# A change to a kernel

A Trainium2 kernel in Tile. Each change is traced through the code before it is run; then its result is given, and at the end why.

## The inputs

From the reference program:

~~~python
D_MODEL = 2048
BATCH = 1
SEQ = 512
DEPTH = 1
M_HEADS = 4
M_DQK = 128
M_DV = 256
M_CHUNK = 128
GATE_CAP = 15.0
A_HEADS = 8
A_DH = 64
A_DV = 2 * A_DH
Q_BLOCK = 128
ROPE_THETA = 10000.0
D_FF = -(-8 * D_MODEL // (3 * 256)) * 256
N_BRANCH = 2
EPS = 1e-6
M_WIDTH = M_HEADS * M_DV
A_WIDTH = A_HEADS * A_DV
SPLIT_SIZES = (M_HEADS * M_DQK, M_HEADS * M_DQK, M_WIDTH, M_WIDTH, 4 * M_HEADS,
               A_HEADS * 2 * A_DH, A_HEADS * 2 * A_DH, A_WIDTH, N_BRANCH * D_MODEL)
D_IN = sum(SPLIT_SIZES)
IN_OFFSETS = tuple(int(o) for o in np.cumsum(SPLIT_SIZES)[:-1])
kernel_name = 'hybrid_mlstm_diffattn_encoder'
_first_inputs = setup_inputs
_narrow_inputs = setup_inputs
~~~

The reference program's inputs, by name, type and shape:

~~~text
x: float32 [1, 512, 2048]
norm1_w: float32 [1, 2048]
w_in: float32 [1, 2048, 10256]
b_igate: float32 [1, 2, 4]
b_fgate: float32 [1, 2, 4]
b_branch_gate: float32 [1, 4096]
mlstm_norm_w: float32 [1, 1024]
lam_q1: float32 [1, 64]
lam_k1: float32 [1, 64]
lam_q2: float32 [1, 64]
lam_k2: float32 [1, 64]
attn_norm_w: float32 [1, 128]
w_branch_m: float32 [1, 1024, 2048]
w_branch_a: float32 [1, 1024, 2048]
w_out: float32 [1, 2048, 2048]
norm2_w: float32 [1, 2048]
w_ffn_in: float32 [1, 2048, 11264]
w_ffn_out: float32 [1, 5632, 2048]
final_norm_w: float32 [2048]
~~~

## The kernel

This version passes the check below.

~~~python
import math
from contextlib import ExitStack
import numpy as np
import concourse.bacc as bacc
import concourse.bass as bass
import concourse.tile as tile
from concourse import mybir
from concourse.bass_utils import run_bass_kernel_spmd
from concourse.masks import make_identity
F32 = mybir.dt.float32
F32R = mybir.dt.float32r
AF = mybir.ActivationFunctionType
ALU = mybir.AluOpType
AX = mybir.AxisListType
PSUM = bass.MemoryType.PSUM
DRAM = bass.MemoryType.DRAM
P = 128
S = 512
NT = S // P
D = 2048
KD = D // P
DFF = 5632
NFF = DFF // P
NSEG = 11
FPS = NFF // NSEG
AH = 8
ADH = 64
ADV = 128
MH = 4
MDK = 128
MDV = 256
MW = MH * MDV
AW = AH * ADV
EPS = 1e-6
CAP = 15.0
LAM_INIT = 0.8 - 0.6 * math.exp(-0.3 * 0)
O_MQ, O_MK, O_MV, O_MO, O_MG = 0, 512, 1024, 2048, 3072
O_AQ, O_AK, O_AV, O_GT = 3088, 4112, 5136, 6160
def _pack(w, cols, kt):
    w = w[:, cols]
    n = w.shape[0] // (kt * P)
    return np.ascontiguousarray(
        w.reshape(n, kt, P, w.shape[1]).transpose(0, 2, 1, 3).reshape(n, P, kt * w.shape[1]))
def _cols(*spans):
    return np.concatenate([np.arange(a, a + n) for a, n in spans])
def pack_inputs(inp):
    f = {k: np.asarray(v) for k, v in inp.items()}
    w_in = f["w_in"][0]
    a = {}
    x = f["x"][0]
    a["x"] = np.ascontiguousarray(x.reshape(NT, P, D))
    a["xT"] = np.ascontiguousarray(x.T.reshape(KD, P, S))
    def stack(w, spans, kt):
        return np.concatenate([_pack(w, _cols(*s), kt) for s in spans])
    a["w_aqk"] = stack(w_in, [[(O_AQ + h * 128, 128), (O_AK + h * 128, 128)] for h in range(AH)], 4)
    a["w_av"] = stack(w_in, [[(O_AV + p * 256, 256)] for p in range(AH // 2)], 4)
    a["w_mv0"] = stack(w_in, [[(O_MV, 256), (O_MG, 16)]], 4)
    a["w_mv"] = stack(w_in, [[(O_MV + h * 256, 256)] for h in range(1, MH)], 4)
    a["w_mqk"] = stack(w_in, [[(O_MQ + h * 128, 128), (O_MK + h * 128, 128)] for h in range(MH)], 4)
    a["w_mo"] = stack(w_in, [[(O_MO + h * 256, 256)] for h in range(MH)], 4)
    a["w_gm"] = stack(w_in, [[(O_GT + c * 256, 256)] for c in range(8)], 4)
    a["w_ga"] = stack(w_in, [[(O_GT + D + c * 256, 256)] for c in range(8)], 4)
    a["w_bm"] = stack(f["w_branch_m"][0], [[(c * 256, 256)] for c in range(8)], 4)
    a["w_ba"] = stack(f["w_branch_a"][0], [[(c * 256, 256)] for c in range(8)], 4)
    a["w_out"] = stack(f["w_out"][0], [[(c * 512, 512)] for c in range(4)], 2)
    a["w_ffi"] = stack(f["w_ffn_in"][0], [[(j * P, P), (DFF + j * P, P)] for j in range(NFF)], 4)
    wo = f["w_ffn_out"][0].reshape(NSEG, FPS // 2, 2, P, 4, 512)
    a["w_ffo"] = np.ascontiguousarray(
        wo.transpose(0, 4, 1, 3, 2, 5).reshape(NSEG * 4 * (FPS // 2), P, 1024))
    def col(v, n):
        return np.ascontiguousarray(v.reshape(n, P).T)
    a["n1w"] = col(f["norm1_w"][0], KD)
    a["n2w"] = col(f["norm2_w"][0], KD)
    a["bbr"] = col(f["b_branch_gate"][0], 2 * KD)
    a["mnw"] = col(f["mlstm_norm_w"][0], MW // P)
    a["anw"] = col(f["attn_norm_w"][0], 1)
    a["fnw"] = np.ascontiguousarray(f["final_norm_w"].reshape(1, D))
    gb = np.stack([f["b_igate"][0], f["b_fgate"][0]], axis=1)
    a["gbias"] = np.ascontiguousarray(gb.reshape(1, 16))
    a["lam"] = np.concatenate(
        [f[n][0] for n in ("lam_q1", "lam_k1", "lam_q2", "lam_k2")]).reshape(1, 256)
    inv = np.float32(10000.0) ** (-np.arange(0, ADH, 2, dtype=np.float32) / np.float32(ADH))
    ang = np.arange(S, dtype=np.float32)[:, None] * inv[None, :].astype(np.float32)
    c, s = np.cos(ang).T.astype(np.float32), np.sin(ang).T.astype(np.float32)
    a["cosr"] = np.ascontiguousarray(np.concatenate([c, c, c, c]))
    a["sinr"] = np.ascontiguousarray(np.concatenate([-s, s, -s, s]))
    return a
def build(ctx, tc, a, out):
    nc = tc.nc
    V, A, G, T = nc.vector, nc.scalar, nc.gpsimd, nc.tensor
    const = ctx.enter_context(tc.tile_pool(name="const", bufs=1))
    small = ctx.enter_context(tc.tile_pool(name="small", bufs=4))
    wpool = ctx.enter_context(tc.tile_pool(name="wpool", bufs=3))
    xpool = ctx.enter_context(tc.tile_pool(name="xpool", bufs=32))
    tpool = ctx.enter_context(tc.tile_pool(name="tpool", bufs=39))
    ppool = ctx.enter_context(tc.tile_pool(name="ppool", bufs=4))
    pspool = ctx.enter_context(tc.tile_pool(name="pspool", bufs=8, space=PSUM))
    dpool = ctx.enter_context(tc.tile_pool(name="dpool", bufs=1, space=DRAM))
    def ps(name):
        return pspool.tile([P, 512], F32, tag="ps", name=name)
    def t_(name, dt=F32, shape=(P, 512)):
        return tpool.tile(list(shape), dt, tag="t", name=name)
    def x_(name, dt=F32):
        return xpool.tile([P, 512], dt, tag="x", name=name)
    def sm(name, n, tag=None, bufs=None):
        return small.tile([P, n], F32, tag=tag or name, name=name, bufs=bufs)
    PAIRS = ((0, 0), (0, 1), (1, 0))
    def mm3(dst, lhs, rhs, first, last, skip=False):
        for i, (l, r) in enumerate(PAIRS):
            T.matmul(dst, lhs[l], rhs[r], start=first and i == 0, stop=last and i == 2,
                     skip_group_check=skip)
    def split(src, hi, lo):
        A.copy(hi, src)
        V.tensor_tensor(lo, src, hi.bitcast(F32), ALU.subtract)
    chunks, pieces, raws, ready = [], [], [], []
    AHEAD = 2
    n2 = FPS // 2
    def chunk(name, srcs, kt, cols, body):
        first = len(pieces)
        pieces.extend((f"{name}_{i}", s_, kt, cols) for i, s_ in enumerate(srcs))
        chunks.append((name, body(name, iter(range(first, first + len(srcs))))))
    def load(n):
        while len(raws) <= min(n, len(pieces) - 1):
            name, src, kt, cols = pieces[len(raws)]
            raw = wpool.tile([P, kt * cols], F32, tag="raw", name=f"raw_{name}")
            nc.sync.dma_start(raw, src)
            raws.append(raw)
    def issue(n):
        load(n)
        while len(ready) <= min(n, len(pieces) - 1):
            name, src, kt, cols = pieces[len(ready)]
            raw = raws[len(ready)]
            raws[len(ready)] = None
            if name.startswith(LAST):
                ready.append(hold(raw, name))
                continue
            hi = wpool.tile([P, kt * cols], F32R, tag="hi", name=f"whi_{name}")
            lo = wpool.tile([P, kt * cols], F32R, tag="lo", name=f"wlo_{name}")
            split(raw, hi, lo)
            ready.append(tuple(w.rearrange("p (k c) -> p k c", k=kt) for w in (hi, lo)))
    LAST = f"fo{NSEG - 1}_"
    def hold(raw, name):
        w = [], []
        for k in range(2):
            al = x_ if int(name.split("_")[-1]) < 2 * n2 else t_
            hh, ll = al(f"h_{name}_{k}", F32R), al(f"l_{name}_{k}", F32R)
            split(raw[:, k * 512:(k + 1) * 512], hh, ll)
            w[0].append(hh)
            w[1].append(ll)
        return w
    def take(it):
        n = next(it)
        issue(n + (AHEAD if n < len(pieces) - 12 else 12))
        w = ready[n]
        ready[n] = None
        return w
    done, tasks, clock = set(), [], [0]
    def later(ns, fn):
        tasks.append((clock[0] + ns, fn))
        tasks.sort(key=lambda t: t[0])
    def tick(ns):
        clock[0] += ns
        while tasks and tasks[0][0] <= clock[0]:
            tasks.pop(0)[1]()
    def advance(ns):
        while ns > 0 and chunks:
            name, body = chunks[0]
            step = next(body, None)
            if step is None:
                chunks.pop(0)
                done.add(name)
            else:
                ns -= step
                tick(step)
    def until(ready_):
        while not ready_():
            advance(1)
    def upto(name):
        while name not in done:
            advance(1)
    MM = 216
    def proj_a(name, it, act, nk, post, mid=None):
        blk = [ps(f"{name}_b{b}") for b in range(2)]
        for g in range(nk // 4):
            w = take(it)
            for k in range(4):
                kk = g * 4 + k
                for b in range(2):
                    sl = slice(b * P, (b + 1) * P)
                    mm3(blk[b], [w[0][:, k, sl], w[1][:, k, sl]], act[kk], kk == 0, kk == nk - 1)
                yield 6 * MM
            if mid:
                mid(g)
        post(blk)
    def proj_b(name, it, mg, post):
        if mg:
            banks = [ps(f"{name}_p{t}") for t in range(NT)]
            view = [banks[t][:, :272] for t in range(NT)]
        else:
            banks = [ps(f"{name}_p{t}") for t in range(2)]
            view = [banks[t // 2][:, (t % 2) * 256:(t % 2) * 256 + 256] for t in range(NT)]
        for g in range(4):
            w = take(it)
            for k in range(4):
                kk = g * 4 + k
                for t in range(NT):
                    sl = slice(t * P, (t + 1) * P)
                    mm3(view[t], [xs[kk][0][:, sl], xs[kk][1][:, sl]], [w[0][:, k], w[1][:, k]],
                        kk == 0 and (mg or t % 2 == 0), kk == KD - 1, skip=not mg)
                yield 6 * MM
        post(view)
    def proj_n(name, it, act, nk, post, mid=None):
        acc = [ps(f"{name}_{t}") for t in range(NT)]
        for g in range(nk // 2):
            w = take(it)
            for k in range(2):
                kk = g * 2 + k
                for t in range(NT):
                    sl = slice(t * P, (t + 1) * P)
                    mm3(acc[t], [act[kk][0][:, sl], act[kk][1][:, sl]], [w[0][:, k], w[1][:, k]],
                        kk == 0, kk == nk - 1)
                yield 12 * MM
            if mid:
                mid(g)
        post(acc)
    ident = const.tile([P, P], F32, name="ident")
    make_identity(nc, ident)
    ones = const.tile([P, P], F32, name="ones")
    G.memset(ones, 1.0)
    zero = const.tile([P, P], F32, name="zero")
    G.memset(zero, 0.0)
    mhalf = const.tile([P, 16], F32, name="mhalf")
    G.memset(mhalf, -0.5)
    maskf = const.tile([P, P], F32, name="maskf")
    maskb = const.tile([P, P], F32, name="maskb")
    G.affine_select(out=maskf, in_=zero, pattern=[[1, P]], base=0, channel_multiplier=-1,
                    compare_op=ALU.is_ge, fill=-1e30)
    G.affine_select(out=maskb, in_=zero, pattern=[[-1, P]], base=0, channel_multiplier=1,
                    compare_op=ALU.is_ge, fill=-1e30)
    def cload(name, n, bcast=False):
        t = const.tile([P, n], F32, name=f"c_{name}")
        G.dma_start(t, a[name].broadcast_to([P, n]) if bcast else a[name])
        return t
    def pow_rstd(dst, ss, n, width):
        m = sm("pw_in", 16)
        V.tensor_scalar(m[:, :width], ss, 1.0 / n, EPS, ALU.mult, ALU.add)
        G.tensor_tensor(dst, m[:, :width], mhalf[:, :width], ALU.pow)
    def bc_rows(cols, name):
        p = ps(name)
        for t in range(NT):
            dg = small.tile([P, P], F32, tag="diag", name=f"{name}_d{t}", bufs=2)
            V.tensor_scalar(dg, ident, cols[:, t:t + 1], None, ALU.mult)
            T.matmul(p[:, t * P:(t + 1) * P], ones, dg, start=True, stop=True)
        return p
    xs, q, vals, sig, mqk, mval, has, hms = [], {}, {}, {}, {}, {}, [], []
    mixs, h2s, fg = [], [None] * KD, {}
    rstd1 = const.tile([P, NT], F32, name="rstd1")
    env = {}
    def rope(p, name, scale, key):
        t = t_(f"{name}_t")
        A.copy(t, p)
        sw = t_(f"{name}_sw")
        for c in range(2):
            b = c * 64
            G.dma_start(sw[b:b + 32], t[b + 32:b + 64])
            G.dma_start(sw[b + 32:b + 64], t[b:b + 32])
        def rest():
            V.tensor_tensor(t, t, env["cosr"], ALU.mult)
            V.tensor_tensor(sw, sw, env["sinr"], ALU.mult)
            V.tensor_tensor(t, t, sw, ALU.add)
            hc = [t_(f"{name}_h{c}", F32R) for c in range(2)]
            l = t_(f"{name}_l", F32R)
            for c in range(2):
                own, oth = slice(c * 64, c * 64 + 64), slice(64 - c * 64, 128 - c * 64)
                scaled_split(t[own], scale, hc[c][own], l[own])
                G.dma_start(hc[c][oth], l[own] if key[1] == 0 else hc[c][own])
            later(5000, lambda: q.__setitem__(key, (hc, l)))
        later(14000 if key[0] == 0 else 9000, rest)
    def qk_chunk(h):
        def post(b):
            rope(b[0], f"q{h}", ADH ** -0.5, (h, 0))
            rope(b[1], f"k{h}", 1.0, (h, 1))
        chunk(f"aqk{h}", [a["w_aqk"][h * 4 + i] for i in range(4)], 4, 256,
              lambda n, it: proj_a(n, it, xs, KD, post))
    def scaled_split(src, scale, hi, lo):
        A.activation(hi, src, AF.Copy, scale=scale)
        V.scalar_tensor_tensor(lo, src, scale, hi.bitcast(F32), ALU.mult, ALU.subtract)
    def v_chunk(p):
        def post(view):
            h = [t_(f"av{p}_h{i}", F32R) for i in range(2)]
            l = [t_(f"av{p}_l{i}", F32R) for i in range(2)]
            for t in range(NT):
                sl = slice((t % 2) * 256, (t % 2) * 256 + 256)
                scaled_split(view[t], rstd1[:, t:t + 1], h[t // 2][:, sl], l[t // 2][:, sl])
            vals[p] = (h, l)
        chunk(f"av{p}", [a["w_av"][p * 4 + i] for i in range(4)], 4, 256,
              lambda n, it: proj_b(n, it, False, post))
    def sig_chunk(key, w, c, bias=None, off=0):
        def post(b):
            for i in range(2):
                t = t_(f"{key}{c}_t{i}")
                V.tensor_tensor(t, b[i], env["rbc"], ALU.mult)
                if bias is None:
                    A.activation(t, t, AF.Sigmoid)
                else:
                    A.activation(t, t, AF.Sigmoid, bias=bias[:, off + 2 * c + i:off + 2 * c + i + 1])
                sig[key, 2 * c + i] = t
        chunk(f"{key}{c}", [a[w][c * 4 + i] for i in range(4)], 4, 256,
              lambda n, it: proj_a(n, it, xs, KD, post))
    def ba_chunk(c):
        def post(b):
            for i in range(2):
                k = 2 * c + i
                s_ = sig.pop(("ga", k))
                V.tensor_tensor(s_, b[i], s_, ALU.mult)
                G.dma_start(env["mixa"][k], s_)
        chunk(f"ba{c}", [a["w_ba"][c * 2 + i] for i in range(2)], 4, 256,
              lambda n, it: proj_a(n, it, has, AW // P, post))
    def bm_chunk(c):
        def post(b):
            for i in range(2):
                k = 2 * c + i
                ma = t_(f"mixa{k}")
                G.dma_start(ma, env["mixa"][k])
                s_ = sig.pop(("gm", k))
                V.tensor_tensor(s_, b[i], s_, ALU.mult)
                V.tensor_tensor(ma, ma, s_, ALU.add)
                hh, ll = x_(f"mixh{k}", F32R), x_(f"mixl{k}", F32R)
                split(ma, hh, ll)
                mixs.append((hh, ll))
        chunk(f"bm{c}", [a["w_bm"][c * 2 + i] for i in range(2)], 4, 256,
              lambda n, it: proj_a(n, it, hms, MW // P, post))
    def mqk_chunk(h):
        def post(b):
            r = []
            for i, sc in ((0, 1.0), (1, MDK ** -0.5)):
                t = t_(f"mqk{h}_t{i}")
                V.scalar_tensor_tensor(t, b[i], sc, env["rbc"], ALU.mult, ALU.mult)
                hh, ll = t_(f"mqk{h}_h{i}", F32R), t_(f"mqk{h}_l{i}", F32R)
                split(t, hh, ll)
                r.append((hh, ll))
            mqk[h] = r
        chunk(f"mqk{h}", [a["w_mqk"][h * 4 + i] for i in range(4)], 4, 256,
              lambda n, it: proj_a(n, it, xs, KD, post))
    def mv_chunk(h):
        def post(view):
            vh = ppool.tile([P, NT, 258], F32R, tag="p", name=f"mvh{h}")
            vl = ppool.tile([P, NT, 258], F32R, tag="p", name=f"mvl{h}")
            if h == 0:
                gate_inputs(view)
            V.tensor_copy(vh[:, :, 256:258], ones[:, 0:8].rearrange("p (t c) -> p t c", c=2))
            V.tensor_copy(vl[:, :, 256:258], zero[:, 0:8].rearrange("p (t c) -> p t c", c=2))
            for t in range(NT):
                scaled_split(view[t][:, :256], rstd1[:, t:t + 1], vh[:, t, 0:256], vl[:, t, 0:256])
            mval[h] = (vh, vl)
        if h == 0:
            chunk("mv0", [a["w_mv0"][i] for i in range(4)], 4, 272,
                  lambda n, it: proj_b(n, it, True, post))
        else:
            chunk(f"mv{h}", [a["w_mv"][(h - 1) * 4 + i] for i in range(4)], 4, 256,
                  lambda n, it: proj_b(n, it, False, post))
    x1 = [[None] * 4 for _ in range(NT)]
    ss2p = sm("ss2p", 16, bufs=1)
    def x1_turn(c):
        for kk in range(c * 4, c * 4 + 4):
            tp = ps(f"x1T{kk}")
            for t in range(NT):
                T.transpose(tp[:, t * P:(t + 1) * P],
                            x1[t][c][:, (kk % 4) * P:(kk % 4 + 1) * P], ident)
            al = t_ if kk < KD // 2 else x_
            hh, ll = al(f"h2h{kk}", F32R), al(f"h2l{kk}", F32R)
            scaled_split(tp, n2w[:, kk:kk + 1], hh, ll)
            h2s[kk] = (hh, ll)
    def wo_chunk(c):
        def mid(g):
            if g == 0:
                for t in range(NT):
                    x1[t][c] = t_(f"x1_{t}_{c}")
                    G.dma_start(x1[t][c], a["x"][t][:, c * 512:(c + 1) * 512])
            if g == 2 and 0 <= c - 1 < 2:
                x1_turn(c - 1)
        def post(acc):
            for t in range(NT):
                V.tensor_tensor(x1[t][c], acc[t], x1[t][c], ALU.add)
                j = t_(f"x1j{t}_{c}")
                A.activation(j, x1[t][c], AF.Square, accum_out=ss2p[:, t * 4 + c:t * 4 + c + 1])
            if c == 3:
                x1_turn(2)
                x1_turn(3)
        chunk(f"wo{c}", [a["w_out"][c * 8 + i] for i in range(8)], 2, 512,
              lambda n, it: proj_n(n, it, mixs, KD, post, mid))
    def rstd2():
        ss2 = sm("ss4", NT, bufs=2)
        V.tensor_reduce(ss2, ss2p.rearrange("p (t c) -> p t c", c=4), AX.X, ALU.add)
        r = sm("rstd2", NT, bufs=1)
        pow_rstd(r, ss2, D, NT)
        env["rbc2"] = t_("rbc2")
        V.tensor_copy(env["rbc2"], bc_rows(r, "rbc2p"))
    def fi_chunk(j):
        def mid(g):
            if j == 0 and g == 0:
                rstd2()
        def post(b):
            g = t_(f"fg{j}")
            V.tensor_tensor(g, b[0], env["rbc2"], ALU.mult)
            sg = t_(f"fs{j}")
            A.activation(sg, g, AF.Sigmoid)
            u = t_(f"fu{j}")
            V.tensor_tensor(u, b[1], env["rbc2"], ALU.mult)
            V.tensor_tensor(u, u, g, ALU.mult)
            V.tensor_tensor(u, u, sg, ALU.mult)
            hh, ll = x_(f"fgh{j}", F32R), x_(f"fgl{j}", F32R)
            split(u, hh, ll)
            fg[j] = (hh, ll)
        chunk(f"fi{j}", [a["w_ffi"][j * 4 + i] for i in range(4)], 4, 256,
              lambda n, it: proj_a(n, it, h2s, KD, post, mid))
    ss3p = sm("ss3p", 16, bufs=1)
    class Seg:
        def __init__(self, s):
            self.s = s
        def __getitem__(self, k):
            return fg[self.s * FPS + k]
    def fo_chunk(s, c):
        def post(acc):
            for t in range(NT):
                V.tensor_tensor(x1[t][c], acc[t], x1[t][c], ALU.add)
        chunk(f"fo{s}_{c}", [a["w_ffo"][(s * 4 + c) * n2 + i] for i in range(n2)], 2, 512,
              lambda n, it: proj_n(n, it, Seg(s), FPS, post))
    def last_chunk():
        s = NSEG - 1
        def body(name, it):
            g = Seg(s)
            w = [[take(it) for _ in range(n2)] for c in range(4)]
            fnw = [t_(f"fnw{c}") for c in range(4)]
            for c in range(4):
                G.dma_start(fnw[c], a["fnw"][:, c * 512:(c + 1) * 512].broadcast_to([P, 512]))
            for t in range(NT):
                sl = slice(t * P, (t + 1) * P)
                xt = x1[t]
                for c in range(4):
                    acc = ps(f"{name}{c}_{t}")
                    for k in range(FPS):
                        wk = w[c][k // 2]
                        mm3(acc, [g[k][0][:, sl], g[k][1][:, sl]],
                            [wk[0][k % 2], wk[1][k % 2]], k == 0, k == FPS - 1)
                    V.tensor_tensor(xt[c], acc, xt[c], ALU.add)
                    j = t_(f"x2j{t}_{c}")
                    A.activation(j, xt[c], AF.Square, accum_out=ss3p[:, t * 4 + c:t * 4 + c + 1])
                    if c < 3:
                        V.tensor_tensor(xt[c], xt[c], fnw[c], ALU.mult)
                    yield 12 * MM
                ss = sm("ss1", 1)
                V.tensor_reduce(ss, ss3p[:, t * 4:t * 4 + 4], AX.X, ALU.add)
                r = sm("rstd3", 1)
                pow_rstd(r, ss, D, 1)
                for c in range(4):
                    if c == 3:
                        V.scalar_tensor_tensor(xt[c], xt[c], r, fnw[c], ALU.mult, ALU.mult)
                    elif c == 2:
                        V.tensor_scalar(xt[c], xt[c], r, None, ALU.mult)
                    else:
                        A.activation(xt[c], xt[c], AF.Copy, scale=r)
                    (nc.sync if c % 2 else nc.scalar).dma_start(
                        out[t][:, c * 512:(c + 1) * 512], xt[c])
        chunk(LAST, [a["w_ffo"][s * 4 * n2 + i] for i in range(4 * n2)], 2, 512, body)
    def attn(h):
        qh = q.pop((h, 0))[0]
        kh, kl = q.pop((h, 1))
        vp = vals[h // 2]
        hp = ps(f"ha{h}")
        pT = {}
        pr = {}
        def scores(qt):
            sl = slice(qt * P, (qt + 1) * P)
            nm, lsum, pc = sm("nm", 2), sm("lsum", 2), []
            for c in range(2):
                cs = slice(c * 64, c * 64 + 64)
                sc = ps(f"s{h}_{qt}_{c}")
                T.matmul(sc, qh[c][:, sl], kh[c], start=True, stop=False)
                T.matmul(sc, qh[c][cs, sl], kl[cs], start=False, stop=True)
                V.tensor_reduce(nm[:, c:c + 1], sc, AX.X, ALU.max, negate=True)
                e = t_(f"e{h}_{qt}_{c}")
                A.activation(e, sc, AF.Exp, bias=nm[:, c:c + 1], accum_out=lsum[:, c:c + 1])
                pc.append(e)
            tick(4 * MM)
            r = sm("rl", 2)
            V.reciprocal(r, lsum)
            V.tensor_scalar(r[:, 1:2], r[:, 1:2], nlam, None, ALU.mult)
            V.tensor_scalar(pc[1], pc[1], r[:, 1:2], None, ALU.mult)
            V.scalar_tensor_tensor(pc[0], pc[0], r[:, 0:1], pc[1], ALU.mult, ALU.add)
            pr[qt] = pc[0]
        def turn(qt):
            if qt % 2 == 0:
                pT[qt // 2] = [ppool.tile([P, NT, 256], F32R, tag="p", name=f"pT{n}{h}_{qt}")
                               for n in "hl"]
            tp = ps(f"tp{h}_{qt}")
            src = pr.pop(qt)
            for kt in range(NT):
                T.transpose(tp[:, kt * P:(kt + 1) * P], src[:, kt * P:(kt + 1) * P], ident)
            sl = slice((qt % 2) * P, (qt % 2 + 1) * P)
            th, tl = pT[qt // 2]
            split(tp.rearrange("p (k q) -> p k q", k=NT), th[:, :, sl], tl[:, :, sl])
        def values(pair):
            th, tl = pT.pop(pair)
            for kt in range(NT):
                o = (kt % 2) * 256 + (h % 2) * P
                mm3(hp[:, pair * 256:(pair + 1) * 256],
                    [vp[0][kt // 2][:, o:o + P], vp[1][kt // 2][:, o:o + P]],
                    [th[:, kt], tl[:, kt]], kt == 0, kt == NT - 1)
        scores(0)
        advance(FILL)
        turn(0)
        scores(1)
        advance(FILL)
        turn(1)
        scores(2)
        values(0)
        advance(FILL)
        turn(2)
        scores(3)
        advance(FILL)
        turn(3)
        advance(1500)
        values(1)
        hr = t_(f"hr{h}")
        A.copy(hr, hp)
        sq = t_(f"hsq{h}")
        V.tensor_tensor(sq, hr, hr, ALU.mult)
        def norm1():
            st = ps(f"hss{h}")
            for t in range(NT):
                T.matmul(st[:, t:t + 1], sq[:, t * P:(t + 1) * P], ones[:, 0:1],
                         start=True, stop=True)
            rs = sm("hrs", NT)
            pow_rstd(rs, st[:, :NT], ADV, NT)
            def norm2():
                o = t_(f"hn{h}")
                V.scalar_tensor_tensor(o, bc_rows(rs, f"hbc{h}"), anw8, hr, ALU.mult, ALU.mult)
                ha.append(o)
            later(2600, norm2)
        later(2600, norm1)
    gnat = const.tile([P, 64], F32, name="gnat")
    negm_d = dpool.tile([8, S], F32, name="negm_d")
    def gate_inputs(view):
        g = sm("g_z", 64, bufs=1)
        for t in range(NT):
            V.scalar_tensor_tensor(g[:, t * 16:(t + 1) * 16], view[t][:, 256:272],
                                   rstd1[:, t:t + 1], gbias, ALU.mult, ALU.add)
        env["g"] = g
    def gates():
        g = env["g"]
        A.activation(g, g, AF.Tanh, scale=1.0 / CAP)
        u = sm("g_u", 64, bufs=1)
        V.tensor_scalar(u, g, CAP, None, ALU.mult)
        ug = u.rearrange("p (t d y h) -> p t d y h", t=NT, d=2, y=2)
        ab = sm("g_ab", 64, bufs=1)
        V.scalar_tensor_tensor(ab, u, -1.0, u, ALU.mult, ALU.max)
        e = sm("g_e", 64, bufs=1)
        A.activation(e, ab, AF.Exp, scale=-1.0)
        z = sm("g_zz", 64, bufs=1)
        V.tensor_scalar(z, e, 2.0, None, ALU.add)
        V.reciprocal(z, z)
        V.tensor_tensor(z, e, z, ALU.mult)
        z2 = sm("g_z2", 64, bufs=1)
        V.tensor_tensor(z2, z, z, ALU.mult)
        pl = sm("g_pl", 64, bufs=1)
        V.tensor_scalar(pl, z2, 1.0 / 17.0, 1.0 / 15.0, ALU.mult, ALU.add)
        for c in (13, 11, 9, 7, 5, 3, 1):
            V.tensor_tensor(pl, pl, z2, ALU.mult)
            V.tensor_scalar(pl, pl, 1.0 / c, None, ALU.add)
        V.scalar_tensor_tensor(pl, pl, 2.0, z, ALU.mult, ALU.mult)
        V.tensor_scalar(ab, u, 0.0, None, ALU.min)
        V.tensor_tensor(pl, ab, pl, ALU.subtract)
        plg = pl.rearrange("p (t d y h) -> p t d y h", t=NT, d=2, y=2)
        advance(8000)
        rr = []
        for d in range(2):
            for y in range(2):
                src = plg if y else ug
                tp = ps(f"gt{d}{y}")
                for t in range(NT):
                    T.transpose(tp[0:4, t * P:(t + 1) * P], src[:, t, d, y, :], ident)
                r = t_(f"grow{d}{y}", shape=(4, 512))
                V.tensor_copy(r, tp[0:4])
                rr.append(r)
        on = t_("gone", shape=(4, 512))
        V.memset(on, 1.0)
        zr = t_("gzero", shape=(4, 512))
        V.memset(zr, 0.0)
        nat = []
        for d in range(2):
            ir, fr = rr[2 * d:2 * d + 2]
            st = 1 if d == 0 else -1
            b = t_(f"gb{d}", shape=(4, 512))
            V.tensor_tensor_scan(b[:, ::st], on, fr[:, ::st], 0.0, ALU.mult, ALU.add)
            V.tensor_tensor(ir, ir, b, ALU.subtract)
            m = t_(f"gm{d}", shape=(4, 512))
            V.tensor_tensor_scan(m[:, ::st], ir[:, ::st], zr, 0.0, ALU.max, ALU.max)
            V.tensor_tensor(b, b, m, ALU.add)
            V.tensor_scalar(b, b, -1.0, 87.0, ALU.mult, ALU.min)
            em = t_(f"ge{d}", shape=(4, 512))
            A.activation(em, b, AF.Exp)
            V.tensor_scalar(m, m, -1.0, None, ALU.mult)
            G.dma_start(negm_d[d * 4:d * 4 + 4], m)
            nat.append((ir, em))
        advance(16000)
        gn = ps("gnat_p")
        for d in range(2):
            for t in range(NT):
                for i, src in enumerate(nat[d]):
                    o = (i * 2 + d) * 16 + t * 4
                    T.transpose(gn[:, o:o + 4], src[:, t * P:(t + 1) * P], ident[0:4, 0:4])
        V.tensor_copy(gnat, gn[:, :64])
    def acol(d, h, t):
        o = d * 16 + t * 4 + h
        return gnat[:, o:o + 1]
    def ecol(d, h, t):
        o = 32 + d * 16 + t * 4 + h
        return gnat[:, o:o + 1]
    def mlstm(h):
        (qh, ql), (kh, kl) = mqk.pop(h)
        v = mval.pop(h)
        mo = [sig.pop(("mo", 2 * h + b)) for b in range(2)]
        nm = []
        for d in range(2):
            m = t_(f"nM{h}_{d}")
            G.dma_start(m, negm_d[d * 4 + h:d * 4 + h + 1, :].broadcast_to([P, S]))
            nm.append(m)
        parts = [[], []]
        for i in range(NT):
            sl = slice(i * P, (i + 1) * P)
            ws = []
            for d in range(2):
                md = sm("md", P, bufs=2)
                V.tensor_tensor(md, nm[d][:, sl], maskf if d == 0 else maskb, ALU.min)
                w = t_(f"mw{h}_{i}_{d}")
                ac = acol(d, h, i)
                A.activation(w[:, sl], md, AF.Exp, bias=ac)
                rest = slice((i + 1) * P, S) if d == 0 else slice(0, i * P)
                if rest.stop > rest.start:
                    A.activation(w[:, rest], nm[d][:, rest], AF.Exp, bias=ac)
                ws.append(w)
            sp = ps(f"ms{h}_{i}")
            mm3(sp, [kh[:, sl], kl[:, sl]], [qh, ql], True, True)
            for d in range(2):
                w = ws[d]
                full = slice(i * P, S) if d == 0 else slice(0, (i + 1) * P)
                V.tensor_tensor(w[:, full], sp[:, full], w[:, full], ALU.mult)
                hh, ll = t_(f"mah{h}_{i}_{d}", F32R), t_(f"mal{h}_{i}_{d}", F32R)
                split(w[:, full], hh[:, full], ll[:, full])
                parts[d].append((hh, ll))
            advance(3900)
        ss = sm("mss", NT)
        hs = []
        for j in range(NT):
            sl = slice(j * P, (j + 1) * P)
            res = []
            for d in range(2):
                pn = ps(f"mn{h}_{j}_{d}")
                rng = range(0, j + 1) if d == 0 else range(j, NT)
                for i in rng:
                    hh, ll = parts[d][i]
                    mm3(pn[:, :258], [hh[:, sl], ll[:, sl]], [v[0][:, i], v[1][:, i]],
                        i == rng[0], i == rng[-1])
                dn = sm("mdn", 1)
                V.tensor_scalar(dn, pn[:, 256:257], -1.0, None, ALU.mult)
                V.scalar_tensor_tensor(dn, pn[:, 256:257], ecol(d, h, j), dn, ALU.max, ALU.max)
                V.reciprocal(dn, dn)
                res.append((pn, dn))
            hf = t_(f"mh{h}_{j}", shape=(P, MDV))
            A.activation(hf, res[0][0][:, :256], AF.Copy, scale=res[0][1])
            V.scalar_tensor_tensor(hf, res[1][0][:, :256], res[1][1], hf, ALU.mult, ALU.add)
            jk = t_(f"mjk{h}_{j}", shape=(P, MDV))
            A.activation(jk, hf, AF.Square, accum_out=ss[:, j:j + 1])
            hs.append(hf)
            advance(1300)
        rs = sm("mrs", NT)
        pow_rstd(rs, ss, MDV, NT)
        for j in range(NT):
            A.activation(hs[j], hs[j], AF.Copy, scale=rs[:, j:j + 1])
        advance(5200)
        tp = [ps(f"mtp{h}_{b}") for b in range(2)]
        for j in range(NT):
            for b in range(2):
                T.transpose(tp[b][:, j * P:(j + 1) * P], hs[j][:, b * P:(b + 1) * P], ident)
        for b in range(2):
            o = t_(f"hm{h}_{b}")
            V.scalar_tensor_tensor(o, tp[b], mnw[:, h * 2 + b:h * 2 + b + 1], mo[b],
                                   ALU.mult, ALU.mult)
            hm.append(o)
    for c in ("aqk0", "av0", "aqk1", "aqk2", "av1", "aqk3", "aqk4", "av2", "aqk5", "aqk6", "av3",
              "aqk7"):
        (qk_chunk if c[1] == "q" else v_chunk)(int(c[-1]))
    mv_chunk(0)
    mqk_chunk(0)
    n1w = const.tile([P, KD], F32, name="c_n1w")
    nc.sync.dma_start(n1w, a["n1w"])
    xraw = []
    for k in range(KD):
        raw = t_(f"xraw{k}")
        nc.sync.dma_start(raw, a["xT"][k])
        xraw.append(raw)
        if k in (0, 3, 7):
            load(k // 3)
    for k in range(KD):
        raw = xraw[k]
        h, l = x_(f"xh{k}", F32R), x_(f"xl{k}", F32R)
        scaled_split(raw, n1w[:, k:k + 1], h, l)
        xs.append((h, l))
        if k in (0, 3, 7):
            issue(k // 3)
    for k in range(KD):
        raw = xraw[k]
        A.activation(raw, raw, AF.Square)
        if k > 1:
            (G if k % 2 else V).tensor_tensor(xraw[k % 2], xraw[k % 2], raw, ALU.add)
    n2w = cload("n2w", KD)
    bbr = cload("bbr", 2 * KD)
    mnw = cload("mnw", MW // P)
    anw = cload("anw", 1)
    gbias = cload("gbias", 16, True)
    lamv = cload("lam", 256, True)
    anw8 = const.tile([P, 1], F32, name="anw8")
    V.tensor_scalar(anw8, anw, 1.0 - LAM_INIT, None, ALU.mult)
    lam = const.tile([P, 2], F32, name="lam")
    nlam = const.tile([P, 1], F32, name="nlam")
    pr = sm("lampr", 128, bufs=1)
    V.tensor_tensor(pr[:, :64], lamv[:, 0:64], lamv[:, 64:128], ALU.mult)
    V.tensor_tensor(pr[:, 64:], lamv[:, 128:192], lamv[:, 192:256], ALU.mult)
    s2 = sm("lams", 2, bufs=1)
    V.tensor_reduce(s2, pr.rearrange("p (a b) -> p a b", a=2), AX.X, ALU.add)
    A.activation(lam, s2, AF.Exp)
    V.scalar_tensor_tensor(nlam, lam[:, 1:2], -LAM_INIT, lam[:, 0:1], ALU.add, ALU.subtract)
    upto("aqk0")
    advance(7 * 6 * MM)
    st = ps("xss")
    for t in range(NT):
        for i in range(2):
            T.matmul(st[:, t:t + 1], xraw[i][:, t * P:(t + 1) * P], ones[:, 0:1],
                     start=i == 0, stop=i == 1)
    pow_rstd(rstd1, st[:, :NT], D, NT)
    env["rbc"] = t_("rbc")
    V.tensor_copy(env["rbc"], bc_rows(rstd1, "rbcp"))
    for n in ("cosr", "sinr"):
        env[n] = t_(n)
        G.dma_start(env[n], a[n])
        V.tensor_tensor(env[n], env[n], env["rbc"], ALU.mult)
    upto("aqk1")
    FILL = 5600
    ha = []
    for h in range(AH):
        upto(f"av{h // 2}")
        until(lambda: (h, 1) in q)
        if h == 6:
            sig_chunk("ga", "w_ga", 0, bbr, KD)
        attn(h)
    until(lambda: len(ha) == AH)
    upto("mqk0")
    for c in range(8):
        if c:
            sig_chunk("ga", "w_ga", c, bbr, KD)
        ba_chunk(c)
    for h in range(MH):
        sig_chunk("mo", "w_mo", h)
        if h + 1 < MH:
            mqk_chunk(h + 1)
            mv_chunk(h + 1)
    for c in range(8):
        sig_chunk("gm", "w_gm", c, bbr, 0)
    for c in range(8):
        bm_chunk(c)
    for c in range(4):
        wo_chunk(c)
    for s in range(NSEG + 1):
        if s < NSEG:
            for j in range(s * FPS, (s + 1) * FPS):
                fi_chunk(j)
        if 0 < s < NSEG:
            for c in range(4):
                fo_chunk(s - 1, c)
    last_chunk()
    env["mixa"] = dpool.tile([KD, P, S], F32, name="mixa_d")
    for h in range(AH):
        hh, ll = t_(f"hah{h}", F32R), t_(f"hal{h}", F32R)
        split(ha[h], hh, ll)
        has.append((hh, ll))
    upto("ga0")
    gates()
    upto("ba7")
    hm = []
    for h in range(MH):
        upto(f"mo{h}")
        mlstm(h)
    for k in range(MW // P):
        hh, ll = t_(f"hmh{k}", F32R), t_(f"hml{k}", F32R)
        split(hm[k], hh, ll)
        hms.append((hh, ll))
    while chunks:
        advance(1)
def kernel(**inputs):
    arrays = pack_inputs(inputs)
    nc = bacc.Bacc("TRN2", target_bir_lowering=False, num_devices=1)
    a = {n: nc.dram_tensor(f"in_{n}", v.shape, mybir.dt.from_np(v.dtype), kind="ExternalInput").ap()
         for n, v in arrays.items()}
    out = nc.dram_tensor("out", (NT, P, D), F32, kind="ExternalOutput").ap()
    with tile.TileContext(nc) as tc:
        with ExitStack() as ctx:
            build(ctx, tc, a, out)
    r = run_bass_kernel_spmd(nc, [{f"in_{n}": v for n, v in arrays.items()}], core_ids=[0])
    return r.results[0]["out"].reshape(1, S, D)
~~~

## The check

Each version is built for the chip and then run in the instruction-level simulator with its race detector on. The run must end, and the outputs must be finite and agree with the reference within bounds. A version can fail by a data race, a semaphore race, a deadlock, NaN or inf, wrong values, a read of memory that it has not written, or a refusal by the build. The simulator fills memory that was never written with NaN and refuses most reads of bytes that still belong to an earlier tile. Tile gives a tile its slot at its first write; tiles of one tag take their slots in the order in which the code first writes them, while other ready work may be reordered; a deadlock over slots is found when the kernel is built.

## Change 1, to the kernel above

~~~diff
--- before.py
+++ after.py
@@ -87,7 +87,18 @@
     return a
 def build(ctx, tc, a, out):
     nc = tc.nc
+    class Ord:
+        def __init__(self, e):
+            self.e = e
+        def __getattr__(self, n):
+            f = getattr(self.e, n)
+            def g(*x, **k):
+                r = f(*x, **k)
+                tc.keep_in_program_order(r)
+                return r
+            return g
     V, A, G, T = nc.vector, nc.scalar, nc.gpsimd, nc.tensor
+    A = Ord(A)
     const = ctx.enter_context(tc.tile_pool(name="const", bufs=1))
     small = ctx.enter_context(tc.tile_pool(name="small", bufs=4))
     wpool = ctx.enter_context(tc.tile_pool(name="wpool", bufs=3))
@@ -117,8 +128,13 @@
     n2 = FPS // 2
     def chunk(name, srcs, kt, cols, body):
         first = len(pieces)
-        pieces.extend((f"{name}_{i}", s_, kt, cols) for i, s_ in enumerate(srcs))
-        chunks.append((name, body(name, iter(range(first, first + len(srcs))))))
+        for i, s_ in enumerate(srcs):
+            if pieces and (first or i):
+                pieces.append((f"{name}_{i}", s_, kt, cols))
+            else:
+                pieces.extend((f"{name}_{i}{k}", s_[:, k * cols:(k + 1) * cols], 1, cols)
+                              for k in range(kt))
+        chunks.append((name, body(name, iter(range(first, len(pieces))))))
     def load(n):
         while len(raws) <= min(n, len(pieces) - 1):
             name, src, kt, cols = pieces[len(raws)]
@@ -150,7 +166,8 @@
         return w
     def take(it):
         n = next(it)
-        issue(n + (AHEAD if n < len(pieces) - 12 else 12))
+        held = len(pieces) - 8 * n2 // 2
+        issue(n + AHEAD if n + AHEAD < held - 1 else len(pieces))
         w = ready[n]
         ready[n] = None
         return w
@@ -181,16 +198,18 @@
     MM = 216
     def proj_a(name, it, act, nk, post, mid=None):
         blk = [ps(f"{name}_b{b}") for b in range(2)]
-        for g in range(nk // 4):
+        kk = g = 0
+        while kk < nk:
             w = take(it)
-            for k in range(4):
-                kk = g * 4 + k
+            for k in range(w[0].shape[1]):
                 for b in range(2):
                     sl = slice(b * P, (b + 1) * P)
                     mm3(blk[b], [w[0][:, k, sl], w[1][:, k, sl]], act[kk], kk == 0, kk == nk - 1)
+                kk += 1
                 yield 6 * MM
             if mid:
                 mid(g)
+            g += 1
         post(blk)
     def proj_b(name, it, mg, post):
         if mg:
@@ -526,19 +545,24 @@
         A.copy(hr, hp)
         sq = t_(f"hsq{h}")
         V.tensor_tensor(sq, hr, hr, ALU.mult)
-        def norm1():
+        def norm():
             st = ps(f"hss{h}")
-            for t in range(NT):
-                T.matmul(st[:, t:t + 1], sq[:, t * P:(t + 1) * P], ones[:, 0:1],
-                         start=True, stop=True)
+            T.matmul(st[0:1], ones[:, 0:1], sq, start=True, stop=True)
+            row = t_(f"hrow{h}", shape=(1, S))
+            A.copy(row, st[0:1])
+            sp = sm("hsp", NT)
+            G.dma_start(sp, row.rearrange("o (p j) -> o p j", j=NT))
             rs = sm("hrs", NT)
-            pow_rstd(rs, st[:, :NT], ADV, NT)
-            def norm2():
-                o = t_(f"hn{h}")
-                V.scalar_tensor_tensor(o, bc_rows(rs, f"hbc{h}"), anw8, hr, ALU.mult, ALU.mult)
-                ha.append(o)
-            later(2600, norm2)
-        later(2600, norm1)
+            pow_rstd(rs, sp, ADV, NT)
+            rd = dpool.tile([1, S], F32, name=f"hrs_d{h}")
+            G.dma_start(rd.rearrange("o (p j) -> (o p) j", j=NT), rs)
+            bc = t_(f"hbc{h}")
+            G.dma_start(bc, rd.broadcast_to([P, S]))
+            def rest():
+                V.scalar_tensor_tensor(hr, hr, anw8, bc, ALU.mult, ALU.mult)
+                ha.append(hr)
+            later(13000, rest)
+        later(4000, norm)
     gnat = const.tile([P, 64], F32, name="gnat")
     negm_d = dpool.tile([8, S], F32, name="negm_d")
     def gate_inputs(view):
@@ -696,19 +720,21 @@
     n1w = const.tile([P, KD], F32, name="c_n1w")
     nc.sync.dma_start(n1w, a["n1w"])
     xraw = []
+    def xload():
+        k = len(xraw)
+        if k < KD:
+            xraw.append(t_(f"xraw{k}"))
+            nc.sync.dma_start(xraw[k], a["xT"][k])
+    for k in range(5):
+        xload()
+        if k < 3:
+            load(k)
     for k in range(KD):
-        raw = t_(f"xraw{k}")
-        nc.sync.dma_start(raw, a["xT"][k])
-        xraw.append(raw)
-        if k in (0, 3, 7):
-            load(k // 3)
-    for k in range(KD):
-        raw = xraw[k]
         h, l = x_(f"xh{k}", F32R), x_(f"xl{k}", F32R)
-        scaled_split(raw, n1w[:, k:k + 1], h, l)
+        scaled_split(xraw[k], n1w[:, k:k + 1], h, l)
         xs.append((h, l))
-        if k in (0, 3, 7):
-            issue(k // 3)
+        xload()
+        advance(1)
     for k in range(KD):
         raw = xraw[k]
         A.activation(raw, raw, AF.Square)
~~~

### Trace

1. The diff in order.
 - `A = Ord(A)`: each ScalarE call made through `A` goes through `tc.keep_in_program_order(r)`.
 - `chunk`: the first piece of all becomes four `[P, 256]` pieces with `kt=1`.
 - `take`: the prefetch rule now uses `held = len(pieces) - 8 * n2 // 2`; it touches tags `raw`, `hi`, `lo`, 3 slots each.
 - `proj_a`: a running `kk` instead of fixed groups of 4.
 - `attn`: `norm1`/`norm2` become `norm`/`rest`: one row matmul, two DRAM tiles' worth of layout change by DMA, an in-place write of `hr`.
 - Prologue: `xload`, five x tiles ahead, with `advance(1)` per split.

2. Piece split. For `aqk0`, `first=0`: at i=0 `pieces` is empty, so four pieces come from `s_[:, k * cols:(k + 1) * cols]`; the source is [128, 1024], so the last slice is 768:1024. At i=1..3 whole pieces follow. `aqk0` owns 0..6, and `range(first, len(pieces))` covers them. In `proj_a` widths are 1,1,1,1,4,4,4 = 16 = KD. For `ba`, nk=8 and two pieces of 4. In `proj_a`, `mid(g)` is used only by `fi`, with g==0 once. Closed.

3. Prologue. Does step kk read `xs[kk]` before it exists? Trip k appends `xs[k]`, then `advance(1)` runs step k: k=0 reads `xs[0]`, k=7 reads `xs[7]`, k=15 reads `xs[15]`. `xload` starts 5 ahead, so `xraw[k]` is loaded earlier each time. Piece 3's copy, issued by the take of piece 1, waits for piece 0's matmuls, whose operands `xh0`, `xl0` come earlier in ScalarE order. Closed.

4. `norm`. `T.matmul(st[0:1], ones[:, 0:1], sq)`: K=128, M=1, N=512 fp32, one bank. `row` is [1, 512] and written by `A.copy`; `sp[p, j]` receives element 4p+j; `pow_rstd` gives `rs` [128, 4]; `rd` is written in the same p, j order and broadcast back. The layouts invert. No DMA touches PSUM. The values agree with the old formula: mean over 128 partitions for each column.

5. Does `until(lambda: len(ha) == AH)` run out of chunks? The count needs the step schedule. One step is 6*216 = 1296 ns; FILL 5600 takes 5 steps, 1500 takes 2, so one head takes 22 steps. After `upto("aqk1")`, the chunks aqk2, av1, aqk3, aqk4, av2, aqk5, aqk6, av3 take 128 steps. Heads 0..5 take 132, so head 6 starts after 4 steps of aqk7. In head 6, aqk7 ends in the third FILL, with mv0 at step 3; head 6 ends at mv0 step 10. From aqk7's end, k7's `rest` is due after 9000 ns: three steps plus the 864 ns tick of `scores(3)`, then four steps, at mv0 step 7. The key is set 5000 ns later, at step 11. Head 7 ends at step 33. `norm` fires at 37, `rest` 11 steps later, at 48. mv0, mqk0 and ga0 give exactly 48 steps, so the loop ends, barely.

6. Prefetch rule while the list is partial. Piece indices: aqk0 0..6, aqk7 47..50, mv0 51..54, mqk0 55..58. `sig_chunk("ga", ...)` at h == 6 appends ga0 as 59..62 before `attn(6)`, so len = 63, held = 55, held-1 = 54.
 - n=48: 50 < 54, `issue(50)`.
 - n=51: 53 < 54, `issue(53)`.
 - n=52: 54 < 54 is false, so `issue(len(pieces))` emits splits for 54..62, nine pieces, in three slots.
 The list's tail is ga0 then, not the held pieces. None is named `LAST`, so all use `hi`/`lo`.

7. Where n=52 falls: mv0 step 5, in head 6's fourth `advance(FILL)`, after `scores(3)`. Question: can ScalarE get past these nine `A.copy(hi, src)` in order? Piece 54 takes 51's slot, 55 takes 52's, 56 takes 53's, 57 takes 54's: all consumed by mv0, whose four PSUM banks are already in use. Piece 58 takes the slot of 55, and 55's readers are mqk0's first matmuls. Every ScalarE instruction emitted after mv0 step 5 is ordered behind the copy of 58.

8. What do mqk0's first matmuls need? They write `mqk0_b0`, a new `ps` tile, first written at mqk0 step 1, after mv0 step 16. Written in code before it, in the same tag, after n=52, among others:
 - `tp6_3` in `turn(3)`: its `e` tiles come from `scores(3)`, before the block, so it can be written.
 - head 7's `s7_0_0` in `scores(0)`, emitted at mv0 step 11, ahead of mqk0 at step 17.
 `s7_0_0` reads `qh[c]` and `kh`. These are written by `scaled_split(t[own], ...)` in `rope`'s `rest`, whose `A.activation(hi, src, AF.Copy, scale=scale)` is emitted at mv0 step 7, two steps after the nine copies. So that activation waits for the copies.

9. The cycle: the copy of piece 58 waits for the release of `hi` of 55; that waits for mqk0's matmuls; those wait for `mqk0_b0`, which may not be first written before `s7_0_0`; that matmul waits for `q7`/`k7`; those wait on ScalarE behind the copy of 58. Could free banks break it? No: first writes follow code order within a tag, whatever is free. Could ScalarE run the q7 split early? That is what the kernel before the change had: its `12` rule also issued far ahead on this partial list, but its ScalarE calls carried no order, so ready work could pass a blocked copy. `tc.keep_in_program_order(r)` takes that away. Its body is not printed; its name is taken at its word.

10. A second strand confirms it: the split in `turn(3)` of head 6 is also behind the copies, so `values(1)` and `hr` of that head stall. The Trainium skill's page on PSUM gives eight banks, with mv0 on four of them, so spare banks are few as well.

11. End of the list: with all chunks present, held is the first of the eight `fo10__` pieces. These go to `x_` and `t_` tiles through `hold`. Whether those waits also close a cycle is not needed, since step 9 comes earlier.

12. Ranking. The row norm, the piece split and the prologue close. The cycle of step 9 rests on fixed code order, not on timing of the chip, and does not depend on the schedule. The forecast is a deadlock over the `hi` slots, found when the kernel is built.

Verdict before the run: it deadlocks (chance of passing: 6 in 100).

### Result

The version deadlocked.

~~~text
DeadlockException: Deadlock detected!
Tile whi_mv0_3_3303 (needed by I-3305, InstTensorCopy from kernel.py::96) is waiting for a slot of tag 'hi' of pool 'wpool' (bufs=3); all of that tag's slots are held by whi_mv0_0_3291, whi_mv0_1_3295, whi_mv0_2_3299.
Tile raw_mqk0_2_3283 (needed by I-3284, InstDMACopy from kernel.py::142) is waiting for a slot of tag 'raw' of pool 'wpool' (bufs=3); all of that tag's slots are held by raw_mqk0_0_3279, raw_mqk0_1_3281, raw_mv0_3_3277.
If the tiles on a line above must be live at the same time, raise bufs= for their tag or give some of them another tag.
  line 832, in kernel: with tile.TileContext(nc) as tc:
~~~

## Trying a fix

Step 9 has the right kind of cycle, but it closes earlier. `advance` pops a finished chunk and still runs a step, so `upto("aqk1")` leaves one step of aqk2 done, and five steps of aqk7 precede head 6. Piece 48 is therefore taken before ga0 exists: len 59, held 51, and 50 < 50 is false. `issue(len(pieces))` emits the copies of 50 to 58. `whi_mv0_3` (54, I-3305) needs the slot of `whi_mv0_0`; mv0's matmuls come after head 6's scores and transposes in tag `ps`, whose exponentials stand behind I-3305 in ScalarE order. `raw_mqk0_2` merely queues behind that. The new `held` line set it off. The subtraction must apply only once the list ends in `LAST` pieces; the ordering itself can stay.

~~~diff
--- before.py
+++ after.py
@@ -167,5 +167,5 @@
     def take(it):
         n = next(it)
-        held = len(pieces) - 8 * n2 // 2
+        held = len(pieces) - (4 * n2 if pieces[-1][0].startswith(LAST) else 0)
         issue(n + AHEAD if n + AHEAD < held - 1 else len(pieces))
         w = ready[n]
~~~

On a partial list the clamp now stops at n + 2, so each copy waits only for matmuls emitted before it. At the end, eight held pieces need 16 x tiles beside 16 live `fg` tiles, exactly 32, and 16 t tiles beside `x1`'s 16, within 39. Head 7's `rest` still fires on ga0's sixteenth and last step, with none spare. The row norm's DMAs, not yet simulated, are the main remaining risk; a pass is likely. Chance of passing: 82 in 100.

The patched version passed the check.

The build's order closes and the simulator's check passes, so the patch cures the fault with `Ord` kept; it was not run on a chip. It gives up the run-ahead beyond `AHEAD` on the partial list. "The new `held` line set it off" is half true: the original 12 rule ran ahead too, and `Ord` is the new link. That ScalarE keeps order rested on a method's name. Head 7's `until` still has no step to spare.

## Why change 1 failed

While chunks are still being added, `len(pieces)` is not the end of the work, and a run-ahead copy can wait on readers that need later work of its own engine. Before the change the list had 56 pieces, and at piece 44 the test 44 < 44 also failed. ScalarE work could then be reordered past a blocked copy; `Ord` removed that protection.

On a chip. The build stops while the instructions are being ordered, so no program exists and nothing reaches a chip.

The trace in hindsight. Step 9 decided it with the right mechanism, at the wrong place. Step 1's "two DRAM tiles' worth" overcounts: each head has one DRAM tile, `rd`. Step 3 places `xl0` in ScalarE order, but VectorE writes it, from `xh0`; the step's conclusion stands. Step 5: "head 6 starts after 4 steps of aqk7" is 5. So mv0 is at step 4, not 3, after the third FILL, and head 6 ends at mv0 step 11, not 10; k7's `rest` comes after four steps, the tick and three steps, so its steps 7, 11 and 48 stand. Step 6: "n=48: 50 < 54" took 63 pieces where there were 59; the take of n=52 then adds ga0's 59 to 62, not nine pieces. Step 7: "n=52" should be 48, so the nine copies come at aqk7 step 5, in head 5's `advance(1500)`, and "four PSUM banks are already in use" is false, as mv0 had not begun. In step 9 the first blocked copy is that of piece 54, not 58, and in steps 8 and 9 the bank that the awaited matmuls write is mv0's, not `mqk0_b0`. Step 8's claim that `tp6_3` can be written is false, because the exponentials of head 6's `scores(3)` come after the nine copies. Step 8's "two steps after the nine copies" and step 10's "mv0 on four of them" fall likewise. Step 9 took `keep_in_program_order` at its name; the result agrees with it. Step 11's doubt is settled: the patched version keeps the rule at the end of the full list, and it passes.

To carry over. When a change pins one engine to program order, check for each run-ahead copy on that engine whether it waits on a slot whose readers need later work of the same engine. Evaluate a prefetch rule built on the length of a list also while the list is still growing.
